# A change to a kernel

A Trainium2 kernel in raw Bass. Each change is traced through the code before it is run; then its result is given, and at the end why.

## The inputs

From the reference program:

~~~python
D_MODEL = 1024
BATCH = 1
SEQ = 512
DEPTH = 2
DEC_BATCH = 8
DEC_SEQ = 8
PAST_LEN = 256
PAGE_SIZE = 128
D_ATTN = D_MODEL // 2
ATTN_HEAD_DIM = 64
N_ATTN_HEADS = D_ATTN // ATTN_HEAD_DIM
ATTN_SCALE = ATTN_HEAD_DIM ** -0.5
D_REC = D_MODEL - D_ATTN
REC_EXPAND = 128
N_REC_HEADS = D_REC // REC_EXPAND
REC_DV = D_REC // N_REC_HEADS
REC_CHUNK = 64
D_FF = 4 * D_MODEL
DILATED_PATTERNS = ((128, 1), (512, 4), (2048, 16))
MAX_WINDOW = max(w for w, _ in DILATED_PATTERNS)
BAND_BLOCK = 128
NUM_BUCKETS = 32
MAX_DISTANCE = MAX_WINDOW
RMS_EPS = 1e-6
NEG_INF = -1e30
MIN_FORGET = 1e-30
IN_COLS = 4 * D_REC + 3 * D_ATTN
kernel_name = "hymba_hgrn2_dilated_swa_decoder_step"
_drawn_inputs = setup_inputs
def setup_inputs(seed: int = 0) -> dict:
    key = jax.random.key(seed)
    ks = jax.random.split(key, 18)
    f32 = jnp.float32
    nrm = lambda k, shape, scale: scale * jax.random.normal(k, shape, f32)
    win = min(MAX_WINDOW, PAST_LEN)
    return {
        "x_prompt": nrm(ks[0], (BATCH, SEQ, D_MODEL), 1.0),
        "x_sample": nrm(ks[1], (DEC_BATCH, DEC_SEQ, D_MODEL), 1.0),
        "state_hgrn": nrm(ks[2], (DEPTH, DEC_BATCH, N_REC_HEADS, REC_EXPAND, REC_DV), 0.5),
        "cache_k": nrm(ks[3], (DEPTH, DEC_BATCH, win, N_ATTN_HEADS, ATTN_HEAD_DIM), 1.0),
        "cache_v": nrm(ks[4], (DEPTH, DEC_BATCH, win, N_ATTN_HEADS, ATTN_HEAD_DIM), 1.0),
        "rel_bias": nrm(ks[5], (NUM_BUCKETS, N_ATTN_HEADS), 0.5),
        "lb_raw": nrm(ks[6], (DEPTH, D_REC), 0.5),
        "w_in": nrm(ks[7], (DEPTH, D_MODEL, IN_COLS), D_MODEL ** -0.5),
        "w_out": nrm(ks[8], (DEPTH, D_MODEL, D_MODEL), D_MODEL ** -0.5),
        "w_up": nrm(ks[9], (DEPTH, D_MODEL, D_FF), D_MODEL ** -0.5),
        "w_down": nrm(ks[10], (DEPTH, D_FF, D_MODEL), D_FF ** -0.5),
        "g_mix_pre": 1.0 + nrm(ks[11], (DEPTH, D_MODEL), 0.02),
        "g_mix_post": 1.0 + nrm(ks[12], (DEPTH, D_MODEL), 0.02),
        "g_mlp_pre": 1.0 + nrm(ks[13], (DEPTH, D_MODEL), 0.02),
        "g_mlp_post": 1.0 + nrm(ks[14], (DEPTH, D_MODEL), 0.02),
        "g_rec_out": 1.0 + nrm(ks[15], (DEPTH, D_REC), 0.02),
        "g_attn_out": 1.0 + nrm(ks[16], (DEPTH, D_ATTN), 0.02),
    }
def setup_inputs(seed=0):
    import zlib
    import numpy as np
    out = dict(_drawn_inputs(seed))
    spreads = {}
    factors = {'g_mix_post': 3.021,
     'g_mlp_pre': 3.179,
     'g_mlp_post': 9.603,
     'g_rec_out': 18.788,
     'g_attn_out': 10.838}
    for name, (base, spread) in spreads.items():
        noise = np.random.default_rng([zlib.crc32(name.encode()), seed]).standard_normal(out[name].shape)
        drawn = base * np.exp(spread * noise) if base else spread * noise
        out[name] = __import__('jax').numpy.asarray(drawn.astype(out[name].dtype))
    for name, factor in factors.items():
        out[name] = (out[name] * factor).astype(out[name].dtype)
    return out
~~~

## The kernel

This version passes the check below. Parts that the changes do not touch are left out, as marked.

~~~python
from collections import namedtuple
from contextlib import ExitStack
import numpy as np
import concourse.bass as bass
from concourse import mybir
F32 = mybir.dt.float32
F32R = mybir.dt.float32r
U8 = mybir.dt.uint8
ALU = mybir.AluOpType
ACT = mybir.ActivationFunctionType
AX = mybir.AxisListType
P = 128
DEPTH, D, FF = 2, 1024, 4096
TP, NB, TB = 512, 8, 8
TS = NB * TB
TT = TP + TS
KC = D // P
HR, HA, DH = 4, 8, 64
HP = HA // 2
PAST = 256
# ... lines 21 to 24 left out
NBUCKET, MAXDIST = 32, 2048
NREL = 640
N_PAR = 4 * KC + HR + HP
NQ = 4
LEVELS, S_LEVELS = 8, 4
BLOCKS = 100
RING = 4
# ... lines 32 to 34 left out
TILES = (((64, P), (192, P), (0, TS)), ((0, P), (P, P)))
# ... lines 36 to 45 left out
        for kind in ORDER[h]:
# ... lines 47 to 61 left out
    for name, kind, q, halves in (("U0A", "U", 0, (0,)), ("D0A", "D", 0, (0,)), ("U1A", "U", 1, (0,))):
        seq.append((name, m_units(kind, q, halves)))
    seq.append(("OB", o_units(1)))
    for name, kind, q, halves in (("D1A", "D", 1, (0,)), ("U2A", "U", 2, (0,)), ("U0B", "U", 0, (1,)),
                                  ("D0B", "D", 0, (1,)), ("U1B", "U", 1, (1,)), ("D1B", "D", 1, (1,)),
                                  ("U2B", "U", 2, (1,)), ("D2", "D", 2, (0, 1)), ("U3A", "U", 3, (0,)), ("D3A", "D", 3, (0,)),
                                  ("U3B", "U", 3, (1,)), ("D3B", "D", 3, (1,))):
# ... lines 69 to 73 left out
        at = {}
# ... lines 75 to 85 left out
def steps_at():
    at = {}
    def put(ph, i, *step):
        at.setdefault((ph, i), []).append(step)
# ... lines 90 to 95 left out
    for lv in range(LEVELS):
        for g in range(2):
            put("IA", 9 + 2 * lv + g, "lev", 0, lv, g)
# ... lines 99 to 110 stand in the diff
        put(*span[26 + u], "pv", 0, u)
        put(*span[25 + u], "pt", 0, u)
        put(*span[24 + u], "sc", 0, u)
# ... lines 114 to 126 stand in the diff
    put("IB", 0, "vc_in", 1)
    for p in range(HP):
        put("IB", 5 + 2 * p, "s_sel", p)
        put("IB", 4 + 2 * p, "s_pv", p)
        put("IB", 3 + 2 * p, "s_pt", p)
        put("IB", 2 + 2 * p, "s_div", p)
# ... lines 133 to 138 stand in the diff
    put("IB", 12, "a_sq", 0)
    put("IB", 13, "a_sum", 0)
    put("IB", 15, "a_spr", 0, 0)
    put("IB", 16, "a_spr", 0, 1)
    for lv in range(LEVELS):
# ... lines 144 to 222 left out
def rel_buckets(dist):
    exact = NBUCKET // 2
    d = np.maximum(dist, exact).astype(np.float32)
    large = exact + (np.log(d / exact) / np.float32(np.log(MAXDIST / exact)) * (NBUCKET - exact)).astype(np.int32)
    return np.where(dist < exact, dist, np.minimum(large, NBUCKET - 1))
def constants():
# ... lines 229 to 235 stand in the diff
    s, r = np.arange(P)[:, None], np.arange(P // 2)[None]
    masks = []
    for lv in range(1, LEVELS):
# ... lines 239 to 241 left out
    masks = np.stack(masks, 1).astype(np.uint8)
    dist = 511 - np.arange(NREL)
    count = sum(((dist >= 0) & (dist % d == 0) & (dist <= w)).astype(int) for w, d in WINDOWS)
    rel = np.zeros((NBUCKET + 1, NREL), np.float32)
    rel[rel_buckets(np.maximum(dist, 0)), np.arange(NREL)] = 8.0 * (count > 0)
    rel[NBUCKET] = np.where(count > 0, 8.0 * np.log(np.maximum(count, 1)), NEG)
    return cst, masks, rel
class Steps:
    def __init__(self, eng, sem):
        self.eng, self.sem, self.n = eng, sem, 0
# ... lines 252 to 256 left out
def build(nc, xT, w, par, lbr, relb, s0, kcT, vc, cst_d, msk_d, rel_d, yT, sp_o, kT_o, v_o, ss_o, rel_row, rel_scr):
    ctx = ExitStack()
    at = [1152]
    def place(name, shape, dt=F32, offset=None):
        size = int(np.prod(shape[1:])) * (1 if dt == U8 else 4)
        if offset is None:
            offset = at[0]
            at[0] += (size + 31) // 32 * 32
        return nc.alloc_sbuf_tensor_at(name, list(shape), dt, offset=offset)
# ... lines 266 to 269 left out
    o_hh, o_hl, o_reg, o_key, o_vt, o_va = [], [], [], [], [], []
    hh, hl, reg, key, vt, va = [], [], [], [], [], []
    for h in range(2):
        n = WIDE[h]
        for tiles, starts, name, shape, dt in ((hh, o_hh, "h_high", [P, KC, n], F32R), (hl, o_hl, "h_rest", [P, KC, n], F32R),
                                               (reg, o_reg, "reg", [P, 24, n], F32), (key, o_key, "key", [P, HP, n], F32),
                                               (vt, o_vt, "v_tok", [P, 3 - h, 512], F32),
# ... lines 277 to 282 stand in the diff
    f4 = [place(f"f_tot4_{h}", [P, HR, WIDE[h] // 4], offset=o_f + 8 * WIDE[h]) for h in range(2)]
# ... lines 284 to 290 stand in the diff
    sqs = place("squares", [P, 2, WIDE[0]])
    ssq = place("square_sum", [P, WIDE[0]])
# ... lines 293 to 296 left out
    masks = place("masks", [P, LEVELS - 1, P // 2], U8)
    ts_cache = place("ts_cache", [P, PAST])
    ts_new = place("ts_new", [P, HP * (TS + 2 * TB)])
# ... lines 300 to 312 left out
    ident = cst[:, 0:P]
    half_ones = cst[:, P:2 * P]
    seq_mask = cst[:, 256:264]
    head_mask = cst[:, 264:272]
    tok_sel = cst[:, 272:288]
    def part(h, first):
        return o_reg[h] + 4 * WIDE[h] * first
    fz = [reg[h][:, 0:4, :] for h in range(2)]
    qq = [reg[h][:, 4:8, :] for h in range(2)]
    qa = [reg[h][:, 8:12, :] for h in range(2)]
# ... lines 323 to 329 stand in the diff
    o_raw, o_sq, ao = fz, qq, qa
# ... lines 331 to 339 stand in the diff
    prob = [place("prob0", [P, 2, 256], offset=o_key[1]), place("prob1", [P, 2, 512], offset=o_hh[1] + 4096)]
    pt = [place("prob_t0", [P, 2, 256], offset=o_key[1] + 2048), place("prob_t1", [P, 2, 512], offset=o_hl[1] + 4096)]
    bias = [[place(f"bias0_{s}", [P, 2, 256], offset=o_va[1] + 2048 * s) for s in range(2)],
# ... lines 343 to 345 left out
    rel_l = place("rel_l", [P, HA], offset=o_vt[1] + 4 * NREL)
    ps = ctx.enter_context(nc.psum_tensor("ps", [P, 8, 512], F32))
# ... lines 348 to 354 stand in the diff
             "ss_done", "ss_max", "sp_exp", "sp_norm", "sp_t", "spt_there", "spv_done", "mo_set", "sel_done", "so_there",
             "a_sq", "a_ms", "a_sum", "a_root", "a_inv", "a_spr", "a_scaled", "a_hi", "a_lo",
             "sq", "ssq", "n_ms", "n_root", "n_inv", "nap", "x_even", "x_odd", "h_hi", "h_even", "h_odd",
             "u_sq", "u_set", "dv", "st_out", "k_out", "v_out", "y_out"]
    S = {n: ctx.enter_context(nc.semaphore(n)) for n in names}
# ... lines 360 to 369 left out
    by = {(o.l, o.ph, o.i): o for o in outs}
    made = {(o.l, o.kind, o.h, o.k, o.tile): o for o in outs}
    def evicted(l, kind, h, k, tile=None):
        o = made[l, kind, h, k, tile]
        return S["ev_" + o.ev], o.evn
# ... lines 375 to 393 left out
    heads = [slice(2 * g, 2 * g + 2) for g in range(2)]
    with nc.Block() as block:
        @block.sync
        def _(sp):
# ... lines 398 to 412 left out
            for v in range(RING, 2 * RING):
                name, value = lo_of[v - RING]
                sp.wait_ge(S[name], value)
# ... lines 416 to 423 left out
            def rel_tab(l, n):
# ... lines 425 to 429 left out
                    .then_inc(S["ts_in"], 16)
                own_keys = ts_new[rows, :].rearrange("p (pair n) -> p pair n", pair=HP)[:, :, TB * b:TB * b + TB]
# ... lines 432 to 451 stand in the diff
                    sp.wait_ge(S["blk"], o.n + 1)
                    if h:
# ... lines 454 to 459 left out
                    else:
                        sp.wait_ge(S["v_out"], 48 * l)
# ... lines 462 to 467 left out
            def kc_in(l, p):
                if p:
                    sp.wait_ge(S["ss_done"], HP * l + p)
                else:
# ... lines 472 to 478 stand in the diff
                else:
                    sp.wait_ge(S["blk"], by[l, "IA", 31].n + 1)
# ... lines 481 to 485 left out
            def k_store(l, h):
                sem, value = evicted(l, "K", h, HP - 1)
                sp.wait_ge(sem, value)
                c = slice(FIRST[h], FIRST[h] + WIDE[h])
                sp.dma_start(kT_o[l:l + 1, :, :, c].rearrange("o p j t -> p (o j) t"), key[h][:]).then_inc(S["k_out"], 16)
            def v_store(l, h):
                sem, value = evicted(l, "V", h, 1, len(TILES[h]) - 1)
                sp.wait_ge(sem, value)
# ... lines 494 to 497 left out
            def state_out(l):
                sp.wait_ge(S["st_done"], 8 * l + 8)
                sp.dma_start(sp_o[l:l + 1].rearrange("o p h v -> p (o h) v"), states[:, :, 0, :]).then_inc(S["st_out"], 16)
# ... lines 501 to 506 left out
            table = {"rel_row": rel_row_, "rel_all": rel_all, "rel_tab": rel_tab, "state_in": state_in, "s_upd": s_upd,
                     "bias_in": bias_in, "kc_in": kc_in, "vc_in": vc_in, "k_store": k_store, "v_store": v_store,
                     "state_out": state_out, "y_store": y_store}
            for o in outs:
                for v in free_at[o.n]:
                    if v + 2 * RING < n_loads:
                        name, value = lo_of[v + RING]
# ... lines 514 to 520 stand in the diff
        def _(pool):
            V = nc.gpsimd
            for n, (tile, value) in enumerate(((ones[:], 1.0), (eps[:], EPS), (rel_l[NBUCKET:NBUCKET + 1, :], 1.0),
# ... lines 524 to 526 left out
                V.memset(tile, value).then_inc(S["one_set"], 1)
# ... lines 528 to 532 left out
            def lev(l, h, lv, g):
                if lv == 0:
                    return
# ... lines 536 to 541 stand in the diff
                s, n, cols, f = level_of(h, lv, g)
# ... lines 543 to 560 stand in the diff
                V.tensor_tensor(hl[h][:, heads[g], :], o_sq[h][:, heads[g], :], hh[h][:, heads[g], :].bitcast(F32),
                                ALU.subtract).then_inc(S["r_lo"], 1)
            def a_spr(l, h, g):
# ... lines 564 to 568 left out
            def post(l, k, h, p):
# ... lines 570 to 574 left out
                V.tensor_tensor(x[:, c, cols], x[:, c, cols], acc[h][:, c, :], ALU.add).then_inc(S["x_odd"], 1)
            def pre(l, k, h, p):
# ... lines 577 to 582 left out
            rest(0)
            for p in range(4):
# ... lines 585 to 591 stand in the diff
        def _(act):
            A = nc.scalar
            def high(v):
                act.wait_ge(S[f"w_in{v % RING}"], 16 * (v // RING + 1))
                A.activation(whi[:, v % RING], raw[:, v % RING], ACT.Copy).then_inc(S["w_hi"], 1)
            def square(m, c, src, n):
# ... lines 598 to 601 left out
                A.activation(sqs[:, c % 2, 0:n], src, ACT.Square).then_inc(S["sq"], 1)
# ... lines 603 to 655 left out
                    if o.l and o.kind == "V" and o.k == 0 and o.tile == 0:
# ... lines 657 to 670 left out
            def after(o):
                n = WIDE[o.h]
                if o.kind == "U":
# ... lines 674 to 679 left out
                    A.activation(uh[o.h][:, o.k, :], tmp[:, s, 0:n], ACT.Square).then_inc(S["u_sq"], 1)
# ... lines 681 to 683 left out
            def k_t(l, h):
                for g in range(2):
                    act.wait_ge(S["k_t"], 4 * l + 2 * h + g + 1)
# ... lines 687 to 702 stand in the diff
            def r_sum(l, h):
                act.wait_ge(S["r_ms"], 2 * l + h + 1)
                if h == 0:
                    A.activation(r_root[0:TS, 8:12], ps[0:TS, 2, 8:12], ACT.Sqrt, bias=eps[0:TS], scale=1.0 / P)
                A.activation(r_root[:, 0:8], ps[:, 2, 0:8], ACT.Sqrt, bias=eps[:], scale=1.0 / P).then_inc(S["r_root"], 1)
            def r_spr(l, h, g):
                k = 4 * l + 2 * h + g
# ... lines 710 to 716 stand in the diff
            def sc_(l, h, u):
                n, k = unit(l, h, u), (2 * h + u % 2 + 1) * P
# ... lines 719 to 755 left out
            def a_sum(l, h):
# ... lines 757 to 759 left out
                A.activation(root[:, 0:16], den2[:, 0:16], ACT.Sqrt, scale=1.0 / DH).then_inc(S["a_root"], 1)
            def a_spr(l, h, g):
                k = 4 * l + 2 * h + g
                act.wait_ge(S["a_scaled"], 2 * k + 2)
                A.activation(hh[h][:, HR + 2 * g:HR + 2 * g + 2, :], a_sq[h][:, heads[g], :], ACT.Copy).then_inc(S["a_hi"], 1)
# ... lines 765 to 770 left out
            for p in range(4):
                pre(0, 0, 0, p)
            high(2)
# ... lines 774 to 781 stand in the diff
                    evict(o)
                if o.kind == "U":
                    after(o)
                for v in free_at[o.n]:
                    if v + RING < n_loads:
                        act.wait_ge(S["blk"], o.n + 1)
# ... lines 788 to 792 left out
        def _(pe):
            held = {}
            def take(*keys):
                for k in keys:
                    if k in held:
                        pe.wait_ge(*held[k])
# ... lines 799 to 847 left out
            def lev(l, h, lv, g):
# ... lines 849 to 860 left out
                def right(ap):
                    return ap if lv == 0 else ap.rearrange("p (n two s) -> p n two s", two=2, s=s)[:, :, 1, :]
                def to(ap):
                    return ap if lv == 0 else ap.rearrange("p (n s) -> p n s", s=s)
                n = P if lv == 0 else P // 2
                for i in range(2):
                    a = 2 * g + i
                    for c in range(2):
                        o0 = (2 * i + c) * n
                        last = pe.matmul(to(ps[:, bank, o0:o0 + n]), kb[h][:, a, pro(h, c)], right(qq[h][:, a, pro(h, c)]),
                                         start=True, stop=True)
                if h == 0 and lv < S_LEVELS:
                    n = n // 2
                    take(5 + g)
# ... lines 875 to 881 stand in the diff
            def k_t(l, h):
                k = 2 * l + h
                for g in range(2):
                    pe.wait_ge(S["k_up"], 14 * k + 12 + g + 1)
                    take(3 + g)
                    for i in range(2):
                        for c in range(2):
                            o0 = (2 * i + c) * P
                            last = pe.transpose(ps[:, 3 + g, o0:o0 + P], kb[h][:, 2 * g + i, pro(h, c)], ident)
                    n = 5 * l + 3 * h + g + 1
                    held[3 + g] = (S["k_there"], n)
# ... lines 893 to 899 stand in the diff
                for g in range(2):
                    pe.wait_ge(S["k_there"], 5 * l + 3 * h + g + 1)
                    take(3 + g)
                    for i in range(2):
                        a = 2 * g + i
                        for c in range(2):
                            o0 = (2 * i + c) * P
                            last = pe.matmul(ps[:, 3 + g, o0:o0 + P], kt[h][:, a, c, :], vt[h][:, c, a * P:a * P + P],
                                             start=True, stop=True)
                    last.then_inc(S["u_done"], 1)
                    held[3 + g] = (S["st_done"], 8 * l + 4 * h + 2 * g + 2)
            def out(l, h):
                k = 2 * l + h
                for g in range(2):
# ... lines 914 to 916 left out
                    for i in range(2):
                        a = 2 * g + i
                        for c in range(2):
                            o0 = (2 * i + c) * P
                            prev = 2 * h + c - 1
                            last = pe.matmul(ps[:, 3 + g, o0:o0 + P], vt[h][:, c, a * P:a * P + P],
                                             sc[h][:, a, c * P:c * P + P], start=True, stop=(prev < 0))
                            if prev >= 0:
                                last = pe.matmul(ps[:, 3 + g, o0:o0 + P], states[:, a, prev % 3, :],
# ... lines 926 to 949 stand in the diff
                take(2)
                for t, (t0, rows) in enumerate(TILES[h]):
                    for a in range(HR):
                        o0 = 4 * t + a
                        last = pe.matmul(ps[0:rows, 2, o0:o0 + 1], o_sq[h][:, a, t0:t0 + rows], ones[:, 0:1],
                                         start=True, stop=True)
                last.then_inc(S["r_ms"], 1)
                held[2] = (S["r_root"], 2 * l + h + 1)
            def r_spr(l, h, g):
# ... lines 959 to 994 left out
            def pv(l, h, u):
                n, i, jj = unit(l, h, u), 2 * h + u % 2, u // 2
                pe.wait_ge(S["pt_there"], n + 1)
                if u == 0:
                    pe.wait_ge(*evicted(l, "V", h, 1, len(TILES[h]) - 1))
                take(2 if h == 0 else 7)
                bank, c0 = (2 if h == 0 else 7), 0
                for j in range(i + 1):
                    for s in range(2):
                        a = 2 * jj + s
                        last = pe.matmul(ps[DH * s:DH * s + DH, bank, c0:c0 + P], va[j // 2][:, j % 2, a * DH:a * DH + DH],
                                         pt[h][:, s, j * P:j * P + P], start=(j == 0), stop=(j == i))
                last.then_inc(S["pv_done"], 1)
                held[bank] = (S["ao_there"], n + 1)
# ... lines 1009 to 1025 stand in the diff
                n = HP * l + p
                pe.wait_ge(S["sp_norm"], n + 1)
                take(6)
                for k2 in range(2):
                    pe.transpose(ps[:, 6, k2 * P:k2 * P + P], ps_s[:, k2 * P:k2 * P + P], ident)
                pe.transpose(ps[0:TS, 6, 256:384], ps_s[:, PAST:PAST + TS], ident).then_inc(S["sp_t"], 1)
# ... lines 1032 to 1053 left out
            def a_sum(l, h):
# ... lines 1055 to 1061 left out
                last.then_inc(S["a_ms"], 1)
                held[2] = (S["a_sum"], 2 * l + h + 1)
            def a_spr(l, h, g):
                pe.wait_ge(S["a_inv"], 2 * l + h + 1)
                for i in range(2):
                    take(5 + i)
                    for t, (t0, rows) in enumerate(TILES[h]):
                        for s in range(2):
                            c = 8 * t + 2 * (2 * g + i) + s
                            last = pe.matmul(ps[DH * s:DH * s + DH, 5 + i, t0:t0 + rows],
                                             inv[0:rows, c:c + 1].broadcast_to([rows, DH]), ident[0:rows, 0:rows],
                                             start=True, stop=True)
                    last.then_inc(S["a_spr"], 1)
# ... lines 1075 to 1082 stand in the diff
                steps(o, table)
        @block.vector
        def _(dve):
# ... lines 1086 to 1126 left out
            def pre(l, k, h, p):
# ... lines 1128 to 1134 left out
                if p < 4:
                    for c in (2 * p, 2 * p + 1):
                        V.scalar_tensor_tensor(acc[h][:, c, :], x[:, c, cols], gain[:, c:c + 1], every[:, 0:n],
                                               ALU.mult, ALU.mult).then_inc(S["nap"], 1)
# ... lines 1139 to 1144 left out
            n_up = [0]
            def evict(o):
                n = WIDE[o.h]
# ... lines 1148 to 1153 stand in the diff
                elif o.kind == "D":
                    dve.wait_ge(S["blk"], o.n + 1)
# ... lines 1156 to 1158 left out
                    else:
                        if o.k == 0:
                            dve.wait_ge(S["ev_d"], made[o.l, "D", o.h, KC - 1, o.tile - 1].evn)
                        V.tensor_tensor(dst, dst, src, ALU.add).then_inc(S["ev_d"], 1)
# ... lines 1163 to 1207 left out
            def rel(l):
# ... lines 1209 to 1211 left out
            def lev(l, h, lv, g):
                k = 2 * l + h
                dve.wait_ge(S["lv"], 16 * k + 2 * lv + g + 1)
# ... lines 1215 to 1227 stand in the diff
                    return
                def right(ap, m):
                    return ap.rearrange("p (c n two s) -> p c n two s", c=m, two=2, s=s)[:, :, :, 1, :]
                V.copy_predicated(out=right(sc[h][:, heads[g], :].rearrange("p a t -> p (a t)"), 4),
                                  mask=masks[:, lv - 1, :].rearrange("p (n s) -> p n s", s=s).unsqueeze(1)
# ... lines 1233 to 1242 stand in the diff
                V.tensor_tensor(q, q, f[:, :, :, 0].unsqueeze(3).broadcast_to([P, 2, n, s]), ALU.mult).then_inc(S["q_up"], 1)
            def upd(l, h):
                for a in range(HR):
                    g, o0 = a // 2, a % 2 * 256
                    dve.wait_ge(S["u_done"], 4 * l + 2 * h + g + 1)
                    dve.wait_ge(S["k_up"], 14 * (2 * l + h) + 12 + g + 1)
                    if l and h == 0 and a == 0:
                        dve.wait_ge(S["st_out"], 16 * l)
                    for c in range(2):
# ... lines 1252 to 1255 left out
                        else:
# ... lines 1257 to 1260 left out
                            ins = V.scalar_tensor_tensor(states[:, a, t % 3, :], states[:, a, (t - 1) % 3, :],
                                                         f_small[h][4][:, a, c:c + 1], src, ALU.mult, ALU.add)
                        if c == 0:
# ... lines 1264 to 1277 stand in the diff
                    V.reciprocal(r_inv[0:TS, 8:12], r_root[0:TS, 8:12])
                V.reciprocal(r_inv[:, 0:8], r_root[:, 0:8]).then_inc(S["r_inv"], 1)
            def r_spr(l, h, g):
                gain = prm[:, l, 4 * KC:4 * KC + HR]
                k = 4 * l + 2 * h + g
                for i in range(2):
                    a = 2 * g + i
                    dve.wait_ge(S["r_spr"], 2 * k + i + 1)
                    V.scalar_tensor_tensor(o_sq[h][:, a, :], o_raw[h][:, a, :], gain[:, a:a + 1], ps[:, 3 + i, 0:WIDE[h]],
                                           ALU.mult, ALU.mult).then_inc(S["r_mul"], 1)
                dve.wait_ge(S["r_mul"], 2 * k + 2)
                if g == 0:
                    dve.wait_ge(*evicted(l, "G", h, HR - 1))
# ... lines 1291 to 1305 left out
            def sc_(l, h, u):
# ... lines 1307 to 1319 left out
                V.tensor_scalar(mx[:, 4 + o:6 + o], mx[:, 8 + o:10 + o], -0.125, None, ALU.mult).then_inc(S["s_max"], 1)
            def s_sc(l, p):
                n = HP * l + p
                if n == 0:
# ... lines 1324 to 1330 stand in the diff
                dve.wait_ge(S["ss_max"], 4 * n + 3)
                V.tensor_scalar(mx[:, 1:2], mx[:, 0:1], -0.125, None, ALU.mult).then_inc(S["ss_max"], 1)
            def s_div(l, p):
# ... lines 1334 to 1337 left out
                V.tensor_scalar(ps_s[:], ps_s[:], mx[:, 3:4], None, ALU.mult).then_inc(S["sp_norm"], 1)
# ... lines 1339 to 1407 left out
    cst, masks, rel = constants()
# ... lines 1409 to 1437 left out
~~~

## The check

Each version is built for the chip and then run in the instruction-level simulator with its race detector on. The run must end, and the outputs must be finite and agree with the reference within bounds. A version can fail by a data race, a semaphore race, a deadlock, NaN or inf, wrong values, a read of memory that it has not written, or a refusal by the build. The simulator fills memory that was never written with NaN and refuses most reads of bytes that still belong to an earlier tile. The race detector takes semaphore waits and drains, with what follows from them, as order. Queue order serves between TensorE's matmuls and transposes, except in the row-tile case below; on another engine it does not order a compute instruction's write after an earlier compute instruction's read, whatever the distance. It also counts as data races, when nothing orders them, two engines on one PSUM bank and 32-partition quadrant, reads included; two matmuls from different row tiles of one tiling mode into one bank and quadrant; and two Pool instructions in which different Q7 cores both read or both write the same 16 partitions, the cores being counted from each operand's start partition. A wait on an engine's compute instruction covers its earlier compute instructions. Most reads of SBUF or PSUM bytes last written under another tensor's name are refused, padding included.

## Change 1, to the kernel above

~~~diff
--- before.py
+++ after.py
@@ -99,12 +99,13 @@
     put("IA", 18, "bias_in", 0, 0)
     put("IA", 18, "bias_in", 0, 1)
     put("IA", 25, "state_in", 0)
-    put("IA", 25, "state_in", 1)
+    put("IA", 25, "state_in", 2)
     put("IA", 20, "q_big", 0)
     put("IA", 20, "k_store", 0)
     put("IA", 26, "k_t", 0)
     put("IA", 26, "q_big", 1)
     put("IA", 27, "kc_in", 0)
+    put("IA", 27, "kc_own", 0)
     put("IA", 28, "v_store", 0)
     span = [("IA", i) for i in range(32)] + [("IB", i) for i in range(IB_CUT)]
     for u in range(8):
@@ -114,13 +115,14 @@
     put("IA", 26, "bias_in", 0, 2)
     put("IA", 28, "bias_in", 0, 3)
     put("IB", 0, "upd", 0)
-    put("IB", 0, "state_in", 2)
+    put("IB", 0, "state_in", 1)
     put("IB", 0, "vc_in", 0)
-    put("IB", 0, "wide", 0)
+    put("IB", 1, "v_t")
+    put("IB", 2, "wide", 0)
     put("IB", 1, "state_in", 3)
     put("IB", 2, "out", 0)
-    for a in range(HR):
-        put("IB", 3 + a, "s_upd", a)
+    for q in range(4):
+        put("IB", 3 + q, "s_upd", q)
     put("IB", 8, "r_sum", 0)
     put("IB", 9, "r_spr", 0, 0)
     put("IB", 10, "r_spr", 0, 1)
@@ -133,6 +135,7 @@
         put("IB", 1 + 2 * p, "s_sc", p)
         if p + 1 < HP:
             put("IB", 1 + 2 * p, "kc_in", p + 1)
+            put("IB", 1 + 2 * p, "kc_own", p + 1)
         if p + 2 < HP:
             put("IB", 4 + 2 * p, "vc_in", p + 2)
             put("IB", 2 + 2 * p, "q_big", p + 2)
@@ -229,7 +232,7 @@
     eye = np.eye(P, dtype=np.float32)
     half = np.kron(np.eye(2), np.ones((DH, DH))).astype(np.float32)
     row = np.arange(P)
-    seq_of_tok = (row // TB)[:, None] == np.arange(NB)[None]
+    seq_of_tok = (row % TS // TB)[:, None] == np.arange(NB)[None]
     head_of_row = ((row % 64) // TB)[:, None] == np.arange(HA)[None]
     tok_of_row = (row // 64 * TB + row % TB)[:, None] == np.arange(2 * TB)[None]
     cst = np.concatenate([eye, half, seq_of_tok, head_of_row, tok_of_row], 1).astype(np.float32)
@@ -277,6 +280,8 @@
                                                (va, o_va, "va_tok", [P, 3 - h, 512], F32)):
             starts.append(at[0])
             tiles.append(place(f"{name}{h}", shape, dt))
+            if tiles is vt and h:
+                at[0] += 4 * HP * TB
     o_f = at[0]
     at[0] += 4096
     f2 = [place(f"f_tot2_{h}", [P, HR, WIDE[h] // 2], offset=o_f) for h in range(2)]
@@ -284,7 +289,7 @@
     f_small = [[place(f"f_tot{8 << i}_{h}", [P, HR, (WIDE[h] if i == 0 else 256) // (8 << i)]) for i in range(5)]
                for h in range(2)]
     states = place("states", [P, HR, 3, P])
-    kts = place("ks_tok", [P, HR * P])
+    kts = place("ks_tok", [P, HR // 2 * P])
     qbig = place("qbig", [P, 2, HP, P])
     ps_s = place("probs_s", [P, PAST + TS])
     pts = place("probs_st", [P, 3 * P])
@@ -323,7 +328,7 @@
     gg = [reg[h][:, 12:16, :] for h in range(2)]
     kb = [reg[h][:, 16:20, :] for h in range(2)]
     sc = [place(f"sc{h}", [P, HR, 256], offset=part(h, 20)) for h in range(2)]
-    scs = place("scs", [P, HR, TS], offset=part(0, 20) + 4096)
+    scs = place("scs", [P, HR // 2, TS], offset=part(0, 20) + 4096)
     acc = [reg[h][:, 0:8, :] for h in range(2)]
     uh = [place(f"u_high{h}", [P, KC, WIDE[h]], F32R, offset=part(h, 8)) for h in range(2)]
     ul = [place(f"u_rest{h}", [P, KC, WIDE[h]], F32R, offset=part(h, 16)) for h in range(2)]
@@ -331,9 +336,9 @@
     kt = [place("k_tok0", [P, HR, 2, P], offset=part(1, 20)), place("k_tok1", [P, HR, 2, P], offset=part(0, 16))]
     a_sq = [place(f"att_sq{h}", [P, HP, WIDE[h]], offset=o_vt[h]) for h in range(2)]
     s_in = [place(f"s_in{a}", [P, NB, P], offset=o)
-            for a, o in enumerate((o_f, part(1, 12), o_hh[0], part(1, 20)))]
+            for a, o in enumerate((o_f, o_hh[0], part(1, 12), part(1, 20)))]
     v_exp = place("v_exp", [P, NB, P], offset=o_hl[0])
-    kc = [place(f"kc{s}", [P, HP, PAST], offset=o) for s, o in enumerate((part(0, 16), o_vt[1]))]
+    kc = [place(f"kc{s}", [P, HP, PAST + TB], offset=o) for s, o in enumerate((part(0, 16), o_vt[1]))]
     vcs = [[place(f"vc{i}{s}", [P, 2, 512], offset=o) for s, o in enumerate(two)]
            for i, two in enumerate(((o_hh[0] + 16 * WIDE[0], o_hl[0] + 16 * WIDE[0]), (o_va[1], part(1, 8))))]
     mo = [place(f"mo{i}", [P, 512], offset=o_key[1] + 2048 * i) for i in range(2)]
@@ -348,7 +353,7 @@
     names = ["x_part0", "x_part1", "x_part2", "x_part3", "x_in1", "c_in", "l_in", "p_in", "one_set", "lb_set", "lb_exp", "rel_mm", "rel_cp", "row_in", "tab_in",
              "ts_in", "w_in0", "w_in1", "w_in2", "w_in3", "w_hi", "w_lo_p", "w_lo_d", "blk", "ev_a", "ev_d",
              "f_set", "gate", "lv", "q_up", "k_up", "k_t", "k_there", "u_done", "st_done", "o_done", "o_there",
-             "v_wide", "su_done", "s_dec", "s_new", "s0_in0", "s0_in1", "s0_in2", "s0_in3", "s_out",
+             "v_wide", "su_done", "s_dec", "s_new", "s0_in0", "s0_in1", "s0_in2", "s0_in3", "s_out0", "s_out1", "v_t", "v_there", "k_own",
              "r_ms", "r_root", "r_inv", "r_spr", "r_mul", "r_scaled", "r_hi", "r_lo",
              "qb", "s_done", "s_max", "p_exp", "p_t", "pt_there", "pv_done", "ao_there",
              "b_in00", "b_in01", "b_in10", "b_in11", "kc_in0", "kc_in1", "vc_in00", "vc_in01", "vc_in10", "vc_in11",
@@ -432,20 +437,23 @@
                 sp.dma_start(own_keys, bass.AP(rel_scr, h * NREL + 511, [[HA * NREL - 1, TB], [0, HP], [1, TB]]))\
                     .then_inc(S["ts_in"], 16)
             def state_in(l, a):
-                sp.wait_ge(S["blk"], by[l, "IA", 25 if a < 2 else 31].n + 1)
+                sp.wait_ge(S["blk"], by[l, "IA", 25 if a in (0, 2) else 31].n + 1)
                 if a == 0:
                     sp.wait_ge(S["k_up"], 28 * l + 14)
                     sp.wait_ge(S["q_up"], 32 * l + 16)
                 if a == 3:
                     sp.wait_ge(S["u_done"], 4 * l + 2)
                 if l:
-                    sp.wait_ge(S["s_out"], 64 * l)
+                    sp.wait_ge(S[f"s_out{a % 2}"], 32 * l)
                 sp.dma_start(s_in[a][:].rearrange("p b v -> p (b v)"),
                              s0[l * HR + a:l * HR + a + 1].rearrange("o p b v -> p (o b v)")).then_inc(S[f"s0_in{a}"], 16)
-            def s_upd(l, a):
-                sp.wait_ge(S["s_new"], HR * l + a + 1)
-                sp.dma_start(ss_o[l * HR + a:l * HR + a + 1].rearrange("o p b v -> p (o b v)"),
-                             s_in[a][:].rearrange("p b v -> p (b v)")).then_inc(S["s_out"], 16)
+            def s_upd(l, q):
+                if q % 2 == 0:
+                    return
+                sp.wait_ge(S["s_new"], 8 * l + 2 * q + 2)
+                for a in (q // 2, q // 2 + 2):
+                    sp.dma_start(ss_o[l * HR + a:l * HR + a + 1].rearrange("o p b v -> p (o b v)"),
+                                 s_in[a][:].rearrange("p b v -> p (b v)")).then_inc(S[f"s_out{q // 2}"], 16)
             def bias_in(l, h, j):
                 if j < 2:
                     o = by[l, "IA", 18] if h == 0 else by[l, "IB", 24]
@@ -472,7 +480,7 @@
                     sp.wait_ge(S["k_t"], 4 * l + 2)
                 for s in range(2):
                     b = l * NB + 2 * p + s
-                    sp.dma_start(kc[s][:], kcT[b:b + 1].rearrange("o p j n -> p (o j) n")).then_inc(S[f"kc_in{s}"], 16)
+                    sp.dma_start(kc[s][:, :, 0:PAST], kcT[b:b + 1].rearrange("o p j n -> p (o j) n")).then_inc(S[f"kc_in{s}"], 16)
             def vc_in(l, p):
                 if p > 1:
                     sp.wait_ge(S["spv_done"], HP * l + p - 1)
@@ -514,7 +522,7 @@
                         sp.wait_ge(S[name], value)
                         load(v + 2 * RING)
                 steps(o, table)
-            for name, value in (("s_out", 64 * DEPTH), ("k_out", 32 * DEPTH), ("v_out", 48 * DEPTH), ("st_out", 16 * DEPTH),
+            for name, value in (("s_out0", 32 * DEPTH), ("s_out1", 32 * DEPTH), ("k_out", 32 * DEPTH), ("v_out", 48 * DEPTH), ("st_out", 16 * DEPTH),
                                 ("y_out", 32)):
                 sp.wait_ge(S[name], value)
         @block.gpsimd
@@ -536,6 +544,8 @@
                 n_done = 14 * (2 * l + h) + 2 * (lv - 1) + g
                 pool.wait_ge(S["lv"], 16 * (2 * l + h) + 2 * lv + g + 1)
                 if lv == 1:
+                    if h and g == 0:
+                        pool.wait_ge(S["s_out0"], 32 * l + 32)
                     pool.wait_ge(S["f_set"], 4 * (2 * l + h) + 2 * g + 2)
                 else:
                     pool.wait_ge(S["k_up"], n_done - 1)
@@ -543,18 +553,26 @@
                 keys = kb[h][:, heads[g], cols].rearrange("p a (n two s) -> p a n two s", two=2, s=s)[:, :, :, 0, :]
                 V.tensor_tensor(keys, keys, f[:, :, :, 1].unsqueeze(3).broadcast_to([P, 2, n, s]), ALU.mult)
                 V.tensor_tensor(tot(h, lv)[:, heads[g], 0:n], f[:, :, :, 0], f[:, :, :, 1], ALU.mult).then_inc(S["k_up"], 1)
-            def wide(l, a):
-                if a == 0:
-                    pool.wait_ge(S["blk"], by[l, "IA", 31].n + 1)
-                    sem, value = evicted(l, "I", 0, 1, 2)
-                    pool.wait_ge(sem, value)
+            def wide(l, i):
+                if i == 0:
+                    pool.wait_ge(S["v_there"], l + 1)
+                    pool.wait_ge(*evicted(l, "I", 0, 1, 2))
                 else:
-                    pool.wait_ge(S["su_done"], HR * l + a)
-                V.tensor_tensor(v_exp[0:TS], vt[0][0:TS, 2, a * P:a * P + P].unsqueeze(1).broadcast_to([TS, NB, P]),
-                                seq_mask[0:TS].unsqueeze(2).broadcast_to([TS, NB, P]), ALU.mult).then_inc(S["v_wide"], 1)
-            def s_upd(l, a):
-                if a + 1 < HR:
-                    wide(l, a + 1)
+                    pool.wait_ge(S["su_done"], 4 * l + 2)
+                V.tensor_tensor(v_exp[:], vt[0][:, 2, i * P:i * P + P].unsqueeze(1).broadcast_to([P, NB, P]),
+                                seq_mask.unsqueeze(2).broadcast_to([P, NB, P]), ALU.mult).then_inc(S["v_wide"], 1)
+            def s_upd(l, q):
+                if q == 1:
+                    wide(l, 1)
+            def kc_own(l, p):
+                if p:
+                    pool.wait_ge(S["ss_done"], HP * l + p)
+                else:
+                    pool.wait_ge(S["k_t"], 4 * l + 2)
+                    pool.wait_ge(*evicted(l, "K", 0, HP - 1))
+                for s in range(2):
+                    c = TB * (2 * p + s)
+                    V.tensor_copy(kc[s][:, :, PAST:PAST + TB], key[0][:, :, c:c + TB]).then_inc(S["k_own"], 1)
             def r_spr(l, h, g):
                 k = 4 * l + 2 * h + g
                 pool.wait_ge(S["r_hi"], k + 1)
@@ -585,7 +603,8 @@
                 pre(0, 0, 0, p)
             for v in range(1, RING):
                 rest(v)
-            table = {"lev": lev, "wide": wide, "s_upd": s_upd, "r_spr": r_spr, "a_spr": a_spr, "post": post, "pre": pre}
+            table = {"lev": lev, "wide": wide, "s_upd": s_upd, "kc_own": kc_own, "r_spr": r_spr, "a_spr": a_spr, "post": post,
+                     "pre": pre}
             for o in outs:
                 steps(o, table)
         @block.scalar
@@ -687,16 +706,19 @@
                     A.activation(kt[h][:, heads[g]], ps[:, 3 + g, :].rearrange("p (a c n) -> p a c n", a=2, c=2), ACT.Copy)\
                         .then_inc(S["k_there"], 1)
                     if g == 1 and h == 0:
-                        A.activation(kts[0:TS, :], ps[0:TS, 2, :], ACT.Copy).then_inc(S["k_there"], 1)
+                        A.activation(kts[:], ps[:, 2, 0:2 * P], ACT.Copy).then_inc(S["k_there"], 1)
+            def v_t(l):
+                act.wait_ge(S["v_t"], l + 1)
+                A.activation(vt[0][TS:P, 2, 0:2 * P], ps[TS:P, 2, 0:2 * P], ACT.Copy).then_inc(S["v_there"], 1)
             def out(l, h):
                 for g in range(2):
                     act.wait_ge(S["o_done"], 4 * l + 2 * h + g + 1)
                     src = ps[:, 3 + g, :].rearrange("p (a t) -> p a t", a=2)
                     A.activation(o_raw[h][:, heads[g], pro(h)], src, ACT.Copy)
                     A.activation(o_sq[h][:, heads[g], pro(h)], src, ACT.Square).then_inc(S["o_there"], 1)
-            def s_upd(l, a):
-                if a == HR - 1:
-                    act.wait_ge(S["su_done"], HR * l + HR)
+            def s_upd(l, q):
+                if q == 3:
+                    act.wait_ge(S["su_done"], 4 * l + 4)
                     src = ps[:, 2, 0:256].rearrange("p (a t) -> p a t", a=HR)
                     A.activation(o_raw[0][:, :, 0:TS], src, ACT.Copy)
                     A.activation(o_sq[0][:, :, 0:TS], src, ACT.Square).then_inc(S["o_there"], 1)
@@ -710,7 +732,7 @@
                 act.wait_ge(S["r_scaled"], k + 1)
                 if g == 0:
                     if h == 0:
-                        act.wait_ge(S["s_out"], 64 * l + 64)
+                        act.wait_ge(S["s_out1"], 32 * l + 32)
                     else:
                         act.wait_ge(S["blk"], by[l, "IB", 27].n + 1)
                 A.activation(hh[h][:, heads[g], :], o_sq[h][:, heads[g], :], ACT.Copy).then_inc(S["r_hi"], 1)
@@ -774,8 +796,8 @@
             high(3)
             act.wait_ge(S["lb_set"], 2)
             A.activation(lb[:], lb[:], ACT.Exp).then_inc(S["lb_exp"], 1)
-            table = {"x_sq": x_sq, "norm_sum": norm_sum, "post": post, "pre": pre, "k_t": k_t, "out": out, "s_upd": s_upd,
-                     "r_sum": r_sum, "r_spr": r_spr, "sc": sc_, "pt": pt_, "pv": pv, "s_sc": s_sc, "s_pt": s_pt,
+            table = {"x_sq": x_sq, "norm_sum": norm_sum, "post": post, "pre": pre, "k_t": k_t, "v_t": v_t, "out": out,
+                     "s_upd": s_upd, "r_sum": r_sum, "r_spr": r_spr, "sc": sc_, "pt": pt_, "pv": pv, "s_sc": s_sc, "s_pt": s_pt,
                      "s_sel": s_sel, "a_sq": a_sq_, "a_sum": a_sum, "a_spr": a_spr}
             for o in outs:
                 if o.kind != "D":
@@ -875,7 +897,7 @@
                     held[5 + g] = (S["q_up"], 16 * k + 2 * lv + g + 1)
                     for i in range(2):
                         a, o0 = 2 * g + i, i * n
-                        last = pe.matmul(to(ps[0:TS, 5 + g, o0:o0 + n]), kb[0][:, a, 0:TS], right(qq[0][:, a, 0:TS]),
+                        last = pe.matmul(to(ps[TS * g:TS * g + TS, 5 + g, o0:o0 + n]), kb[0][:, a, 0:TS], right(qq[0][:, a, 0:TS]),
                                          start=True, stop=True)
                 last.then_inc(S["lv"], 1)
                 held[bank] = (S["q_up"], 16 * k + 2 * lv + g + 1)
@@ -893,7 +915,8 @@
                     if g == 1 and h == 0:
                         take(2)
                         for a in range(HR):
-                            last = pe.transpose(ps[0:TS, 2, a * P:a * P + P], kb[0][:, a, 0:TS], ident)
+                            r, o0 = TS * (a // 2), a % 2 * P
+                            last = pe.matmul(ps[r:r + TS, 2, o0:o0 + P], kb[0][:, a, 0:TS], ident, start=True, stop=True)
                         held[2] = (S["k_there"], 5 * l + 3)
                     last.then_inc(S["k_t"], 1)
             def upd(l, h):
@@ -926,24 +949,39 @@
                                                  qq[h][:, a, pro(h, c)], start=False, stop=True)
                     last.then_inc(S["o_done"], 1)
                     held[3 + g] = (S["o_there"], 5 * l + 3 * h + g + 1)
-            def s_upd(l, a):
-                pe.wait_ge(S[f"s0_in{a}"], 16 * (l + 1))
-                o0 = a * TS
+            def v_t(l):
+                pe.wait_ge(*evicted(l, "I", 0, 1, 2))
                 take(2)
-                held.pop(2, None)
-                pe.matmul(ps[:, 2, o0:o0 + TS], vt[0][0:TS, 2, a * P:a * P + P], scs[0:TS, a, :], start=True, stop=False)
-                for b in range(NB):
-                    pe.matmul(ps[:, 2, o0 + b * TB:o0 + b * TB + TB], s_in[a][:, b, :], qq[0][:, a, b * TB:b * TB + TB],
-                              start=False, stop=(b == NB - 1))
-                pe.wait_ge(S["v_wide"], HR * l + a + 1)
+                pe.matmul(ps[TS:P, 2, 0:2 * P], ident[0:TS, 0:TS], vt[0][0:TS, 2, 2 * P:4 * P], start=True, stop=True)\
+                    .then_inc(S["v_t"], 1)
+                held[2] = (S["v_there"], l + 1)
+            def s_upd(l, q):
+                i, half = q // 2, q % 2
+                pair = (i, i + 2)
+                if half == 0:
+                    for a in pair:
+                        pe.wait_ge(S[f"s0_in{a}"], 16 * (l + 1))
+                    take(2)
+                    held.pop(2, None)
+                    for m, a in enumerate(pair):
+                        r = slice(TS * m, TS * m + TS)
+                        pe.matmul(ps[:, 2, a * TS:a * TS + TS], vt[0][r, 2, i * P:i * P + P], scs[r, i, :],
+                                  start=(m == 0), stop=False, skip_group_check=True)
+                for a in pair:
+                    for b in range(4 * half, 4 * half + 4):
+                        c = b * TB
+                        pe.matmul(ps[:, 2, a * TS + c:a * TS + c + TB], s_in[a][:, b, :], qq[0][:, a, c:c + TB],
+                                  start=False, stop=(b == NB - 1), skip_group_check=True)
+                pe.wait_ge(S["v_wide"], 2 * l + i + 1)
                 pe.wait_ge(S["k_there"], 5 * l + 3)
                 take(3, 4)
-                for half in range(2):
-                    last = pe.matmul(ps[:, 3 + half, :].rearrange("p (b v) -> p b v", b=4), kts[0:TS, a * P:a * P + P],
-                                     v_exp[0:TS, 4 * half:4 * half + 4, :], start=True, stop=True)
-                    held[3 + half] = (S["s_new"], HR * l + a + 1)
+                for m in range(2):
+                    r = slice(TS * m, TS * m + TS)
+                    last = pe.matmul(ps[:, 3 + m, :].rearrange("p (b v) -> p b v", b=4), kts[r, i * P:i * P + P],
+                                     v_exp[r, 4 * half:4 * half + 4, :], start=True, stop=True)
+                    held[3 + m] = (S["s_new"], 8 * l + 2 * q + m + 1)
                 last.then_inc(S["su_done"], 1)
-                if a == HR - 1:
+                if q == 3:
                     held[2] = (S["o_there"], 5 * l + 3)
             def r_sum(l, h):
                 pe.wait_ge(S["o_there"], 5 * l + (3 if h == 0 else 5))
@@ -1009,17 +1047,15 @@
             def s_sc(l, p):
                 n = HP * l + p
                 pe.wait_ge(S["qb"], n + 1)
-                pe.wait_ge(*evicted(l, "K", 0, HP - 1))
                 take(5)
                 q = qbig[:, p % 2]
                 for s in range(2):
                     pe.wait_ge(S[f"kc_in{s}"], 16 * (n + 1))
+                pe.wait_ge(S["k_own"], 2 * n + 2)
                 for j in range(HP):
                     for s in range(2):
-                        pe.matmul(ps[64 * s:64 * s + 64, 5, 0:PAST], q[:, j, 64 * s:64 * s + 64], kc[s][:, j, :],
-                                  start=(j == 0), stop=(j == HP - 1))
-                for j in range(HP):
-                    last = pe.matmul(ps[:, 5, PAST:PAST + TS], q[:, j, :], key[0][:, j, 0:TS], start=(j == 0), stop=(j == HP - 1))
+                        last = pe.matmul(ps[64 * s:64 * s + 64, 5, 0:PAST + TB], q[:, j, 64 * s:64 * s + 64], kc[s][:, j, :],
+                                         start=(j == 0), stop=(j == HP - 1))
                 last.then_inc(S["ss_done"], 1)
                 held[5] = (S["ss_max"], 4 * n + 2)
             def s_pt(l, p):
@@ -1075,8 +1111,8 @@
                     held[5 + i] = (S["a_scaled"], 8 * l + 4 * h + 2 * g + i + 1)
             pe.wait_ge(S["one_set"], 2)
             norm_sum(0, 0, 0)
-            table = {"norm_sum": norm_sum, "rel": rel, "lev": lev, "k_t": k_t, "upd": upd, "out": out, "s_upd": s_upd,
-                     "r_sum": r_sum, "r_spr": r_spr, "sc": sc_, "pt": pt_, "pv": pv, "s_sc": s_sc, "s_pt": s_pt,
+            table = {"norm_sum": norm_sum, "rel": rel, "lev": lev, "k_t": k_t, "v_t": v_t, "upd": upd, "out": out,
+                     "s_upd": s_upd, "r_sum": r_sum, "r_spr": r_spr, "sc": sc_, "pt": pt_, "pv": pv, "s_sc": s_sc, "s_pt": s_pt,
                      "s_pv": s_pv, "s_sel": s_sel, "a_sum": a_sum, "a_spr": a_spr}
             for o in outs:
                 gemm(o)
@@ -1148,6 +1184,8 @@
                 src = ps[:, o.n % GEMM_BANKS, 0:n]
                 if o.kind in ("Q", "G"):
                     n_gate[0] += 1
+                    if o.kind == "G" and o.h and o.k == 0:
+                        dve.wait_ge(S["s_out0"], 32 * o.l + 32)
                     dve.wait_ge(S["gate"], n_gate[0])
                     dst = (qq if o.kind == "Q" else gg)[o.h][:, o.k, :]
                     V.tensor_tensor(dst, src, tmp[:, gate_slot[o.n], 0:n], ALU.mult).then_inc(S["ev_d"], 1)
@@ -1215,13 +1253,16 @@
                 if lv:
                     dve.wait_ge(S["q_up"], 16 * k + 2 * (lv - 1) + g + 1)
                 s, n, cols, f = level_of(h, max(lv, 1), g)
+                own_rows = slice(TS * g, TS * g + TS)
                 if lv == 0:
+                    if h and g == 0:
+                        dve.wait_ge(S["s_out1"], 32 * l + 32)
                     V.tensor_tensor(sc[h][:, heads[g], :].rearrange("p a (c t) -> p (a c) t", c=2),
                                     ps[:, 3 + g, :].rearrange("p (c t) -> p c t", t=P),
                                     ident.unsqueeze(1).broadcast_to([P, 4, P]), ALU.mult)
                     if h == 0:
-                        V.tensor_tensor(scs[0:TS, heads[g], :], ps[0:TS, 5 + g, 0:128].rearrange("p (a t) -> p a t", a=2),
-                                        ident[0:TS, 0:TS].unsqueeze(1).broadcast_to([TS, 2, TS]), ALU.mult)
+                        V.tensor_tensor(scs[own_rows], ps[own_rows, 5 + g, 0:128].rearrange("p (a t) -> p a t", a=2),
+                                        ident[own_rows, own_rows].unsqueeze(1).broadcast_to([TS, 2, TS]), ALU.mult)
                     dve.wait_ge(S["f_set"], 4 * k + 2 * g + 2)
                     V.tensor_tensor(qq[h][:, heads[g], :], qq[h][:, heads[g], :], fz[h][:, heads[g], :], ALU.mult)\
                         .then_inc(S["q_up"], 1)
@@ -1233,10 +1274,10 @@
                                   .broadcast_to([P, 4, 64 // s, s]),
                                   data=ps[:, 3 + g, 0:256].rearrange("p (c n s) -> p c n s", c=4, s=s))
                 if h == 0 and lv < S_LEVELS:
-                    V.copy_predicated(out=right(scs[0:TS, heads[g], :].rearrange("p a t -> p (a t)"), 2),
-                                      mask=masks[0:TS, lv - 1, 0:32].rearrange("p (n s) -> p n s", s=s).unsqueeze(1)
+                    V.copy_predicated(out=right(scs[own_rows].rearrange("p a t -> p (a t)"), 2),
+                                      mask=masks[own_rows, lv - 1, 32 * g:32 * g + 32].rearrange("p (n s) -> p n s", s=s).unsqueeze(1)
                                       .broadcast_to([TS, 2, 32 // s, s]),
-                                      data=ps[0:TS, 5 + g, 0:64].rearrange("p (c n s) -> p c n s", c=2, s=s))
+                                      data=ps[own_rows, 5 + g, 0:64].rearrange("p (c n s) -> p c n s", c=2, s=s))
                 if lv > 1:
                     dve.wait_ge(S["k_up"], 14 * k + 2 * (lv - 2) + g + 1)
                 q = qq[h][:, heads[g], cols].rearrange("p a (n two s) -> p a n two s", two=2, s=s)[:, :, :, 1, :]
@@ -1264,14 +1305,18 @@
                             own(ins)
                         else:
                             ins.then_inc(S["st_done"], 1)
-            def s_upd(l, a):
-                s = s_in[a]
-                dve.wait_ge(S["su_done"], HR * l + a + 1)
-                V.tensor_tensor(s[:], s[:], f_small[0][0][:, a, 0:NB].unsqueeze(2).broadcast_to([P, NB, P]), ALU.mult)\
-                    .then_inc(S["s_dec"], 1)
-                dve.wait_ge(S["s_dec"], HR * l + a + 1)
-                V.tensor_tensor(s[:].rearrange("p b v -> p (b v)"), s[:].rearrange("p b v -> p (b v)"),
-                                ps[:, 3:5, :].rearrange("p a b -> p (a b)"), ALU.add).then_inc(S["s_new"], 1)
+            def s_upd(l, q):
+                i, half = q // 2, q % 2
+                dve.wait_ge(S["su_done"], 4 * l + q + 1)
+                for m, a in enumerate((i, i + 2)):
+                    s = s_in[a][:, 4 * half:4 * half + 4, :]
+                    V.tensor_tensor(s, s, f_small[0][0][:, a, 4 * half:4 * half + 4].unsqueeze(2).broadcast_to([P, 4, P]), ALU.mult)\
+                        .then_inc(S["s_dec"], 1)
+                for m, a in enumerate((i, i + 2)):
+                    n = 8 * l + 2 * q + m + 1
+                    s = s_in[a][:, 4 * half:4 * half + 4, :]
+                    dve.wait_ge(S["s_dec"], n)
+                    V.tensor_tensor(s, s, ps[:, 3 + m, :].rearrange("p (b v) -> p b v", b=4), ALU.add).then_inc(S["s_new"], 1)
             def r_sum(l, h):
                 dve.wait_ge(S["r_root"], 2 * l + h + 1)
                 if h == 0:
@@ -1324,7 +1369,9 @@
                     dve.wait_ge(S["ts_in"], 16 * 4 * HA)
                 dve.wait_ge(S["ss_done"], n + 1)
                 V.tensor_tensor(ps_s[:, 0:PAST], ps[:, 5, 0:PAST], ts_cache[:], ALU.add).then_inc(S["ss_max"], 1)
-                V.tensor_tensor(ps_s[:, PAST:PAST + TS], ps[:, 5, PAST:PAST + TS], ts_new[:, p * TS:p * TS + TS], ALU.add)\
+                V.tensor_tensor(ps_s[:, PAST:PAST + TS].rearrange("p (b t) -> p b t", b=NB),
+                                ps[:, 5, PAST:PAST + TB].unsqueeze(1).broadcast_to([P, NB, TB]),
+                                ts_new[:, p * TS:p * TS + TS].rearrange("p (b t) -> p b t", b=NB), ALU.add)\
                     .then_inc(S["ss_max"], 1)
                 dve.wait_ge(S["ss_max"], 4 * n + 2)
                 V.reduce_max(mx[:, 0:1], ps_s[:], AX.X).then_inc(S["ss_max"], 1)
~~~

### Trace

1. Hunks in order.
- Schedule: `state_in` 1 and 2 swap places; `kc_own`, `v_t` are added; `wide` 0 moves to IB 2; `s_upd` is indexed by q.
- `seq_of_tok` repeats on rows 64..127.
- 128 bytes of padding follow `vt[1]`; `kts` becomes [P,256], `scs` [P,2,64]; the `s_in[1]`/`s_in[2]` offsets swap; `kc` becomes [P,4,264].
- Semaphores: `s_out` splits into `s_out0/1`; `v_t`, `v_there`, `k_own` are new.
- SP: `state_in` waits, `s_upd` stores two heads at odd q, `kc_in` writes columns 0:256, final waits.
- Pool: `lev` waits on `s_out0`; `wide` covers 128 partitions; `kc_own` copies into `kc[s][:, :, 256:264]`.
- ACT: `kts` copy, `v_t` copy into `vt[0][64:128, 2, 0:256]`, `s_upd`, `r_spr` waits on `s_out1`.
- PE: `lev` output rows, `k_t` matmuls into bank 2, `v_t`, new `s_upd` (banks 2, 3, 4), `s_sc` (bank 5).
- DVE: G eviction wait, `lev` on `own_rows`, `s_upd` halves, `s_sc` broadcast.

2. PE `s_upd` at q=0: i=0, half=0, pair=(0,2). After `take(2)` the loop issues:
- m=0: `ps[:, 2, 0:64]`, stationary `vt[0][0:64, 2, 0:128]`, moving `scs[0:64, 0, :]`, start=True.
- m=1: `ps[:, 2, 128:192]`, stationary `vt[0][64:128, 2, 0:128]`, moving `scs[64:128, 0, :]`, start=False.

Both contract over 64 partitions and write 128 output partitions, so they share one tiling mode. The Trainium skill, "TensorE: Matmul & The Clock Gate", states that the row of the tile position comes from the start partition of the SBUF operands. So m=0 is row tile 0 and m=1 is row tile 64. Both outputs lie in bank 2, in all four quadrants.

3. Does anything order the two? The loop body is the single `pe.matmul(...)` with no `then_inc`, and no `pe.wait_ge` stands between the trips. All waits of the `half == 0` branch precede the first trip. Queue order does not serve across row tiles. The Trainium skill, "PSUM — Partial Sum Buffer", states that different row tiles may not access one bank at the same time, that software has to synchronise them, and that disjoint columns are no protection for colliding accesses in general. The pair is an unordered bank conflict, issued back to back on every schedule. It recurs at q=2: columns 64:128 from rows 0:64, then 192:256 from rows 64:128, in each layer.

4. Accumulation bits in bank 2. At q=0 the m=0 start clears the whole bank's bits; m=1 then overwrites 128:192. The state matmuls add at columns a*64+8b, b=0..3, and b=4..7 at q=1, onto set bits. At q=2, m=0 (a=1) clears the bits again. Heads 0 and 2 are complete by then and their data stays. m=1 (a=3) overwrites 192:256. The sums are right, and `skip_group_check=True` is given on these calls.

5. Second row-tiled pair in `s_upd`: `ps[:, 3 + m, :]` with `kts[r, ...]`, `v_exp[r, ...]`. Row tile 0 goes to bank 3 and row tile 64 to bank 4, 4×128 = 512 columns each. Different banks, so no conflict. `held[3+m]` is `s_new` 8l+2q+m+1; DVE increments `s_new` twice per q, giving 1,2 at q=0 and 7,8 at q=3. `su_done` sits on the m=1 matmul, four per layer, which matches `4 * l + q + 1` and `4 * l + 4`.

6. `k_t`, `lev` and `v_t` on PE. `k_t` uses `kb[0][:, a, 0:TS]` over 128 partitions, output rows 0:64 (a=0,1) and 64:128 (a=2,3), columns 0:128 and 128:256. These are column tiles, allowed in one bank. `kts[:]` reads exactly `ps[:, 2, 0:256]`, all written. `lev` writes rows 64g of bank 5+g, and DVE reads `ps[own_rows, 5 + g]`, consistently. `v_t` multiplies `ident[0:64, 0:64]` by `vt[0][0:64, 2, 256:512]` into `ps[64:128, 2, 0:256]` after `take(2)`. ACT copies it after `S["v_t"]`, and `held[2] = v_there` guards the next taker, which also covers PE's read of `vt[0][64:128]` at q=0.

7. DVE `lev` operands at g=1: `ident[64:128, 64:128]` is the 64-identity. `scs`, `masks` and PSUM all start at partition 64. Mask columns 32:64 on rows 64:128 depend on the mask formula, whose lines are left out.

8. `wide`: i=0 waits `v_there` ≥ l+1 and the eviction of tile 2, so rows 64:128, columns 0:256 are written. i=1 waits `su_done` ≥ 4l+2, the end of q=1's reads of `v_exp`. `v_wide` gives two per layer; PE waits `2 * l + i + 1`. In PE order `v_t` at IB 1 precedes `s_upd` at IB 3, so these waits form no cycle.

9. Stores. q=1 waits `s_new` ≥ 8l+4 and stores heads 0 and 2 on `s_out0`; q=3 waits 8l+8 and stores heads 1 and 3 on `s_out1`. Each semaphore gains 32 per layer, and every wait is a multiple of 32, so only both DMAs together meet it. `state_in` waits `s_out{a % 2}`: a=0,2 map to 0 and a=1,3 to 1, correct. Aliases: `s_in[0]` at `o_f` is guarded by Pool `lev` on `s_out0`, `s_in[2]` at `part(1, 12)` (`gg[1]`) by the G eviction wait, `s_in[1]` at `o_hh[0]` by `r_spr` on `s_out1`, `s_in[3]` at `part(1, 20)` by DVE `lev` at lv 0. Whether the G eviction of half 1 falls after IB 4 in the queues depends on lines left out.

10. `kc` size is 4×264×4 = 4224 bytes. `kc[1]` has `vt[1]`, 2×512×4 = 4096 bytes, plus the 128 added: exact. `kc[0]` has four rows of `reg[0]` from 16; with 320 columns (192+128 in `TILES`) that is 5120 bytes, enough. `kc_own` waits `ss_done` ≥ 4l+p, as `kc_in` does, and the two write disjoint columns. `k_own` rises by two per p; PE waits 2n+2, which is 2 at n=0 and 16 at n=7. The removed `evicted(l, "K", ...)` wait is carried through Pool at p=0. `s_sc` writes 264 columns per 64-row column tile from full-depth operands, in separate quadrants. DVE's broadcast reads columns 256:264, written. `scs` at `part(0, 20)+4096` needs 512 of the remaining 1024 bytes.

11. Weighing. Counts, space and accumulation close on printed lines. The mask formula and the half-1 step placement are unseen and support no finding. The fault that follows from printed lines is that of steps 2 and 3: two 64-row matmuls from row tiles 0 and 64 into bank 2 with no wait between them. It is certain on every schedule and first arises at IB 3 of layer 0. The forecast is a data race reported on PSUM bank 2 in PE `s_upd`.

Verdict before the run: it fails with a data race (chance of passing: 7 in 100).

### Result

The version failed with a data race.

~~~text
PsumBankConflict: PSUM bank conflict (core 0): PE WRITE(ps) and the earlier PE WRITE(ps) both use PSUM bank 2, partitions 0-31, and nothing orders them: the earlier instruction is PE instruction #1054 and engine PE is only synchronized with PE instructions through #985. PSUM collision: two Tensor Engine matmuls from different row tiles (stationary operands at SBUF partitions 0 and 64, tiling mode 64x128) write the same PSUM bank quadrant (partitions 0-127 and 0-127) without ordering. The PE array runs different row tiles of one tiling mode concurrently; on trn2 this is NRT error 1004 (PSUM_COLLISION) at 4 or more fp32 columns per matmul and silently wrong sums at 1-2 columns.
Prior Instruction I-6174 :  PE Matmult wait:S[v_there]>=1 out=[dt.float32@ps_set+1024:[[4096, 128], [1, 64]]] in=[dt.float32@scs_107_set:[[128, 64], [1, 64]], dt.float32@v_tok0_57_set+1024:[[1536, 64], [1, 128]]] start_tensor_calc=True stop_tensor_calc=False tile_size=(64, 128) tile_position=(0, 0) 
Current Instruction I-6175 :  PE Matmult out=[dt.float32@ps_set+1152:[[4096, 128], [1, 64]]] in=[dt.float32@scs_107_set+8192:[[128, 64], [1, 64]], dt.float32@v_tok0_57_set+99328:[[1536, 64], [1, 128]]] start_tensor_calc=False stop_tensor_calc=False tile_size=(64, 128) tile_position=(64, 0) 
~~~

## Trying a fix

Steps 2 and 3 found this fault. Instructions I-6174 and I-6175 are the `m=0` and `m=1` trips, from SBUF partitions 0 and 64 in mode 64x128. Both write PSUM bank 2, and PE is synchronized with itself only through #985, before #1054. The repair supplies a completion wait between the trips.

~~~diff
--- before.py
+++ after.py
@@ -355,5 +355,5 @@
              "f_set", "gate", "lv", "q_up", "k_up", "k_t", "k_there", "u_done", "st_done", "o_done", "o_there",
              "v_wide", "su_done", "s_dec", "s_new", "s0_in0", "s0_in1", "s0_in2", "s0_in3", "s_out0", "s_out1", "v_t", "v_there", "k_own",
-             "r_ms", "r_root", "r_inv", "r_spr", "r_mul", "r_scaled", "r_hi", "r_lo",
+             "su_own", "r_ms", "r_root", "r_inv", "r_spr", "r_mul", "r_scaled", "r_hi", "r_lo",
              "qb", "s_done", "s_max", "p_exp", "p_t", "pt_there", "pv_done", "ao_there",
              "b_in00", "b_in01", "b_in10", "b_in11", "kc_in0", "kc_in1", "vc_in00", "vc_in01", "vc_in10", "vc_in11",
@@ -966,6 +966,10 @@
                     for m, a in enumerate(pair):
                         r = slice(TS * m, TS * m + TS)
-                        pe.matmul(ps[:, 2, a * TS:a * TS + TS], vt[0][r, 2, i * P:i * P + P], scs[r, i, :],
-                                  start=(m == 0), stop=False, skip_group_check=True)
+                        if m:
+                            pe.wait_ge(S["su_own"], 2 * l + i + 1)
+                        last = pe.matmul(ps[:, 2, a * TS:a * TS + TS], vt[0][r, 2, i * P:i * P + P], scs[r, i, :],
+                                         start=(m == 0), stop=False, skip_group_check=True)
+                        if m == 0:
+                            last.then_inc(S["su_own"], 1)
                 for a in pair:
                     for b in range(4 * half, 4 * half + 4):
~~~

`su_own` rises once at q=0 and once at q=2 of each layer, so `2 * l + i + 1` is met exactly by the `m=0` matmul issued just before, and no cycle arises. The next `m=0` at q=2 follows q=1's `take(3, 4)` on `s_new`, which covers q=0's `m=1`. The state matmuls use another tiling mode. The main risk is a fault hidden behind this one, in the aliases of `kc[1]`, the unseen mask formula or the half-1 step placement. Chance of passing: 75 in 100.

The patched version passed the check.

The pass confirms that ordering the `m=0` and `m=1` matmuls closes the conflict, and shows no second fault behind it; the patched version was not run on a chip. The patch cures the fault with the one missing order at each of q=0 and q=2. It gives up the overlap of the two row tiles. Moving the `m=1` matmul to the odd q, after that q's `take(3, 4)`, would order it after `m=0`, but would not be enough alone: the `m=0` matmul of q=2 is issued before q=2's own `take(3, 4)`, and no printed wait orders it after q=1's `m=1`.

## Why change 1 failed

Matmuls from different row tiles of one tiling mode must be synchronised before they share a bank and quadrant, and queue order does not do it: the message states the rule, and so does the Trainium skill, "PSUM — Partial Sum Buffer". In the earlier passing kernel every row-limited operand of `s_upd` read rows `0:TS`, a single row tile, so queue order sufficed. By the message and that page, a chip would raise error 1004 at 64 columns; no version was run on a chip.

The trace in hindsight. The trace's forecast was right, and steps 2 and 3 decided it. Step 7 (mask columns 32:64 on rows 64:128) and step 9 (place of the half-1 G eviction) rested on left-out lines and said so. The patched version changes only `names` and PE `s_upd`, so its pass settles both doubts for the simulator. It keeps the order in which step 4 lists the matmuls, so the pass also bears out that step's account of the accumulation bits in bank 2. The trace named no second fault; the recurrence at q=2 in step 3 is covered by the same wait, with value 2l+2.

To carry over. When a change moves matmul operands onto different start partitions with a contraction under 128, list each matmul's row tile and PSUM bank. Two row tiles of one tiling mode writing one bank and quadrant need an order between them that rests on a semaphore wait, direct or through another engine, or on a drain, even at disjoint columns.
